# A change to a kernel

A Trainium2 kernel in raw Bass. Each change is traced through the code before it is run; then its result is given, and at the end why.

## The inputs

From the reference program:

~~~python
D_MODEL = 1024
BATCH = 1
SEQ = 256
DEPTH = 2
MIX_WIDTH = 1024
MIX_A = MIX_WIDTH // 2
MIX_B = MIX_WIDTH - MIX_A
MIX_C = MIX_WIDTH // 2
MIX_D = MIX_WIDTH - MIX_C
MLSTM_HEADS = 4
MLSTM_DH = MIX_A // MLSTM_HEADS
MLSTM_CHUNK = 64
LRU_HEADS = 4
LRU_DH = MIX_B // LRU_HEADS
LRU_CONV = 4
LRU_C = 8.0
S5_GROUP = 16
S5_GROUPS = MIX_C // S5_GROUP
S5_STATE = 64
GLA_HEADS = 4
GLA_DK = 64
GLA_DV = MIX_D // GLA_HEADS
GLA_GATE_RANK = 16
GLA_GATE_TEMP = 16.0
GLA_CHUNK = 64
N_EXPERTS = 64
TOP_K = 8
N_GROUPS = 8
TOPK_GROUPS = 4
D_EXPERT = 256
D_SHARED = 256
ROUTED_SCALE = 2.5
MOE_BLOCK = 128
N_EVEN = (DEPTH + 1) // 2
N_ODD = DEPTH // 2
ALPHA = (2.0 * DEPTH) ** 0.25
BETA = (8.0 * DEPTH) ** -0.25
EPS = 1e-5
F32 = jnp.float32
EVEN_SPLITS = [MIX_A, 2 * MIX_A, 3 * MIX_A, 4 * MIX_A, 4 * MIX_A + 2 * MLSTM_HEADS, 4 * MIX_A + 2 * MLSTM_HEADS + MIX_B]
EVEN_IN = 4 * MIX_A + 2 * MLSTM_HEADS + 2 * MIX_B
kernel_name = 'hybrid_mlstm_rglru_s5_gla_moe_deepnorm'
~~~

The reference program's inputs, by name, type and shape:

~~~text
x: float32 [1, 256, 1024]
ln1_w: float32 [2, 1024]
ln1_b: float32 [2, 1024]
ln2_w: float32 [2, 1024]
ln2_b: float32 [2, 1024]
w_out: float32 [2, 1024, 1024]
w_in_even: float32 [1, 1024, 3080]
mlstm_gate_b: float32 [1, 8]
mlstm_norm_w: float32 [1, 512]
lru_conv_w: float32 [1, 4, 512]
lru_conv_b: float32 [1, 512]
lru_wa: float32 [1, 4, 128, 128]
lru_ba: float32 [1, 512]
lru_wx: float32 [1, 4, 128, 128]
lru_bx: float32 [1, 512]
lru_lambda: float32 [1, 512]
w_in_odd: float32 [1, 1024, 2064]
s5_lam_re: float32 [1, 32, 64]
s5_lam_im: float32 [1, 32, 64]
s5_b_re: float32 [1, 32, 64, 16]
s5_b_im: float32 [1, 32, 64, 16]
s5_c_re: float32 [1, 32, 16, 64]
s5_c_im: float32 [1, 32, 16, 64]
s5_d: float32 [1, 512]
s5_log_dt: float32 [1, 32]
s5_glu_w: float32 [1, 512, 512]
s5_glu_b: float32 [1, 512]
gla_gate_w: float32 [1, 16, 256]
gla_gate_b: float32 [1, 256]
gla_norm_w: float32 [1, 512]
router_w: float32 [2, 1024, 64]
router_bias: float32 [2, 64]
exp_w_gate: float32 [2, 64, 1024, 256]
exp_w_up: float32 [2, 64, 1024, 256]
exp_w_down: float32 [2, 64, 256, 1024]
sh_w_gate: float32 [2, 1024, 256]
sh_w_up: float32 [2, 1024, 256]
sh_w_down: float32 [2, 256, 1024]
~~~

## The kernel

This version passes the check below. Parts that the changes do not touch are left out, as marked.

~~~python
import numpy as np
from contextlib import ExitStack
import concourse.bass as bass
from concourse import mybir
F32 = mybir.dt.float32
BF16 = mybir.dt.bfloat16
FR = mybir.dt.float32r
I32 = mybir.dt.int32
ALU = mybir.AluOpType
ACT = mybir.ActivationFunctionType
AX = mybir.AxisListType
P = 128
D = 1024
SEQ = 256
TT = SEQ // P
KC = D // P
NH = 4
DK = 64
LC = 64
NT = 16
NE = 64
NG = 8
TOPK = 8
TOPK_GROUPS = 4
DE = 256
JE = DE // P
CAP = 32
MAX_PASS = P // CAP
NSLOT = 4
OCT = 8
PAIRS = NE // 2
ALPHA = 4.0 ** 0.25
EPS = 1e-5
ROUTED_SCALE = 2.5
EW = KC * DE
BIG = 1e30
class Chain:
    def __init__(self, eng, sem):
        self.eng, self.sem, self.n = eng, sem, 0
    def link(self, ins):
        self.n += 1
        ins.then_inc(self.sem, 1)
        self.eng.wait_ge(self.sem, self.n)
class Banks:
    def __init__(self, tiles, full, done_a, done_d, jobs, fixed, turns=8, turn=0):
        self.tiles, self.full_sem, self.done = tiles, full, {"a": done_a, "d": done_d}
        self.jobs, last, count = {}, {}, {"a": 0, "d": 0}
        for i, (name, reader) in enumerate(jobs):
            b = fixed[name] if name in fixed else turn % turns
            turn += name not in fixed
            if reader:
                count[reader] += 1
            self.jobs[name] = (b, i + 1, reader, count.get(reader, 0), last.get(b))
            last[b] = name
    def tile(self, name):
        return self.tiles[self.jobs[name][0]]
    def full(self, name):
        return self.full_sem, self.jobs[name][1]
    def read(self, name):
        _, _, reader, n, _ = self.jobs[name]
        return self.done[reader], n
    def wait_free(self, pe, name):
        before = self.jobs[name][4]
        if before:
            pe.wait_ge(*self.read(before))
def build(nc, A, out, stages=("mix0", "moe0", "mix1", "moe1")):
    ctx = ExitStack()
    with ctx:
        def next_offset():
            return -(-nc.sbuf_base // 32) * 32
        def sb(name, shape, dt=F32):
            return ctx.enter_context(nc.sbuf_tensor(name, shape, dt))
        def sem(name):
            return ctx.enter_context(nc.semaphore(name))
        def sems(prefix, names):
            return {n: sem(f"{prefix}{n}") for n in names.split()}
        ew = sb("expert_weights", [P, NSLOT, 3 * EW])
# ... lines 78 to 96 left out
        bank = [ctx.enter_context(nc.psum_tensor(f"bank{i}", [P, 512], F32)) for i in range(8)]
# ... lines 98 to 158 left out
        S = sems("s_", "x_loaded x_loaded1 consts dve_chain act_chain pool_chain h_ready alpha_once out_stored "
                 "ln_stats ln_std")
        LN = [sems(f"ln{k}_", "params") for k in range(4)]
        MO = [sems(f"moe{l}_", "router_in tA tD hT_a hT_d rank_next sh_gu sh_silu sh_hidden halves halves_sb scores_psum scores "
# ... lines 163 to 173 left out
            MO[l]["second_part"] = sem(f"moe{l}_second_part")
            MO[l]["last_part"] = sem(f"moe{l}_last_part")
            MO[l]["gu_part"] = sem(f"moe{l}_gu_part")
        ring_in = [sem(f"ring_in{i}") for i in range(2)]
        ring = []
        def ring_add(name, parts):
            ring.append((name, parts))
# ... lines 181 to 206 left out
        def slot_of(name):
            return wring[:, ring_no[name] % 2, :]
# ... lines 209 to 212 left out
        def octet_tokens(l, v, c):
            if v == 0:
                flat = slot_of(f"sh_gu{l}")[:, c * 512:(c + 1) * 512]
            elif c < KC // 2:
                flat = hT[:, 2 * c:2 * c + 2, :].rearrange("p c s -> p (c s)")
            else:
                flat = octet_high[:, c - KC // 2, :]
            return flat.rearrange("p (e t s) -> p e t s", e=OCT, t=TT)
        def ring_free(name):
            l = int(name[-1])
            if name.startswith("sh"):
                return MO[l]["gu_full"], PAIRS - OCT // 2
            if name == LAST_OUT[l]:
                return (M0, M1)[l]["out_full"], 2 * TT
            return (B0, B1)[l].full(LAST_READER[name])
        LAST_OUT = ("out_a0", "out_b1")
        LAST_READER = {"xb0": "xb1", "k0": "k1", "q0": "q1", "v0": "v1", "gb0": "gb1", "o0": "o1", "out_b0": "out3",
                       "u1": "u1", "qk1": "qk1", "v1": "v1", "r1": "r1", "glu1": "gl1", "out_a1": "out3"}
        def ring_load(sp, n):
            if n >= 2:
                sp.wait_ge(*ring_free(ring[n - 2][0]))
            for off, c, w, src in ring[n][1]:
                sp.dma_start(wring[:, n % 2, off:off + c * w].rearrange("p (c w) -> p c w", w=w), src)\
                  .then_inc(ring_in[n % 2], 16)
        def ring_arrived(eng, name):
            n = ring_no[name]
            parts = sum(len(ring[m][1]) for m in range(n + 1) if m % 2 == n % 2)
            eng.wait_ge(ring_in[n % 2], 16 * parts)
        def ew_gu(s, c):
            return ew[:, s, 0:2 * EW].rearrange("p (w c f) -> p w c f", w=2, c=KC)[:, :, c, :]
        def ew_d(s):
            return ew[:, s, 2 * EW:3 * EW].rearrange("p (j n) -> p j n", j=JE)
        stage_no = {st: k for k, st in enumerate(stages)}
        block = ctx.enter_context(nc.Block())
        def wait_h(eng, st, t=TT - 1):
            k = stage_no[st]
            if k == 0:
                eng.wait_ge(S["x_loaded"], 32)
                eng.wait_ge(S["x_loaded1"], 16)
            else:
                eng.wait_ge(S["h_ready"], TT * (k - 1) + t + 1)
        def expert_load(sp, m, l, e, s):
            src_g = A["exp_w_gate"][l, e].rearrange("(p c) f -> p (c f)", c=KC)
            src_u = A["exp_w_up"][l, e].rearrange("(p c) f -> p (c f)", c=KC)
            sp.dma_start(ew[:, s, 0:EW], src_g).then_inc(m["gu_in"][s // 2], 16)
            sp.dma_start(ew[:, s, EW:2 * EW], src_u).then_inc(m["gu_in"][s // 2], 16)
        def expert_chunks(sp, l, e, s, chunks, landed):
            lo, hi = chunks[0] * DE, (chunks[-1] + 1) * DE
            src_g = A["exp_w_gate"][l, e].rearrange("(p c) f -> p (c f)", c=KC)
            src_u = A["exp_w_up"][l, e].rearrange("(p c) f -> p (c f)", c=KC)
            sp.dma_start(ew[:, s, lo:hi], src_g[:, lo:hi]).then_inc(landed, 16)
            sp.dma_start(ew[:, s, EW + lo:EW + hi], src_u[:, lo:hi]).then_inc(landed, 16)
        def down_half(sp, l, e, s, part, landed):
            src = A["exp_w_down"][l, e].rearrange("(p j) n -> p j n", j=JE)
            sp.dma_start(ew_d(s)[:, :, part * 512:(part + 1) * 512], src[:, :, part * 512:(part + 1) * 512])\
              .then_inc(landed, 16)
        def down_src(l, e):
            return A["exp_w_down"][l, e].rearrange("(p j) n -> p (j n)", j=JE)
        def sp_ln_params(sp, k, w, b):
            if k:
                sp.wait_ge(S["h_ready"], TT * k)
            sp.dma_start(lnw[:, :], w.partition_broadcast(P)).then_inc(LN[k]["params"], 16)
            sp.dma_start(lnb[:, :], b.partition_broadcast(P)).then_inc(LN[k]["params"], 16)
# ... lines 276 to 309 left out
        def sp_mix1(sp, npass):
            k = stage_no["mix1"]
            sp.wait_ge(MO[0]["y_parts"], npass * PAIRS)
            sp.dma_start(ws1[:, 6144:9216], A["s5_c"][:, 0:3072]).then_inc(M1["c_in"], 16)
            ring_load(sp, ring_no["u1"])
# ... lines 315 to 333 left out
        def first_load(sp, m, l, s):
            expert_load(sp, m, l, s, s)
            sp.dma_start(ew[:, s, 2 * EW:3 * EW], down_src(l, s)).then_inc(m["d_in"][s // 2], 16)
        LATE_SLOTS = ((2, 3), (3,))
        LN_INPUT = {"mix0": M0["out_full"], "mix1": M1["out_full"], "moe0": MO[0]["acc_full"], "moe1": MO[1]["acc_full"]}
        LAST_PARTS = ((0, 0, D), (1, 0, 512), (1, 512, D))
        def sp_moe(sp, l):
# ... lines 341 to 355 left out
            sp_ln_params(sp, k, A["ln2_w"][l], A["ln2_b"][l])
            def refill(base, it, u):
                sp.wait_ge(m["gu_full"], (base - 1) * 2 + u + 1)
                for s in (2 * u, 2 * u + 1):
                    expert_load(sp, m, l, it * NSLOT + s, s)
                sp.wait_ge(m["y_hi_full"], (base - 1) * 2 + u + 1)
                for s in (2 * u, 2 * u + 1):
                    sp.dma_start(ew[:, s, 2 * EW:3 * EW], down_src(l, it * NSLOT + s)).then_inc(m["d_in"][u], 16)
            def first_refill(ps):
                for part, (chunks, landed) in enumerate(((range(0, 2), m["gu_in"][0]), (range(2, 4), m["second_part"]))):
                    sp.wait_ge(m["gu_part"], 2 * ps + part + 1)
                    for s in range(2):
                        expert_chunks(sp, l, NSLOT + s, s, chunks, landed)
                sp.wait_ge(m["gu_full"], ps * PAIRS + 1)
                for s in range(2):
                    expert_chunks(sp, l, NSLOT + s, s, range(4, KC), m["last_part"])
                sp.wait_ge(m["y_hi_full"], ps * PAIRS + 1)
                for s in range(2):
                    sp.dma_start(ew[:, s, 2 * EW:3 * EW], down_src(l, NSLOT + s)).then_inc(m["d_in"][0], 16)
            def last_refill(ps):
                sp.wait_ge(m["gu_full"], ps * PAIRS + PAIRS - 2)
                for chunks, landed in ((range(0, 4), m["gu_in"][1]), (range(4, KC), m["second_part"])):
                    for s in (2, 3):
                        expert_chunks(sp, l, NE - NSLOT + s, s, chunks, landed)
                sp.wait_ge(m["y_hi_full"], ps * PAIRS + PAIRS - 2)
                for part, landed in enumerate((m["d_in"][1], m["last_part"])):
                    for s in (2, 3):
                        down_half(sp, l, NE - NSLOT + s, s, part, landed)
            def refills(ps):
                first_refill(ps)
                refill(ps * (NE // NSLOT) + 1, 1, 1)
                with sp.Fori(2, NE // NSLOT - 1) as it:
                    for u in range(2):
                        refill(ps * (NE // NSLOT) + it, it, u)
                refill(ps * (NE // NSLOT) + NE // NSLOT - 1, NE // NSLOT - 1, 0)
                last_refill(ps)
            refills(0)
            sp.wait_ge(m["npass"], 1)
            npass = sp.value_load(npass_i[0:1, 0:1], min_val=1, max_val=MAX_PASS)
            with sp.If(npass > 1):
                with sp.Fori(1, npass) as ps:
                    for u in range(2):
                        refill(ps * (NE // NSLOT), 0, u)
                    refills(ps)
            return npass
        def view(off, *shape, base=ws):
            n = int(np.prod(shape))
            v = base[:, off:off + n]
            if len(shape) == 2:
                v = v.rearrange("p (a b) -> p a b", a=shape[0])
            if len(shape) == 3:
                v = v.rearrange("p (a b c) -> p a b c", a=shape[0], b=shape[1])
            return v
        DH = 128
# ... lines 410 to 415 left out
        V = dict(views)
# ... lines 417 to 422 left out
        B0 = Banks(bank, M0["full"], M0["done_a"], M0["done_d"],
# ... lines 424 to 429 left out
                   {"out0": 0, "out1": 1, "out2": 2, "out3": 3, "yT0": 4, "yT1": 5, "G": 4, "gate_sum": 3}, turn=4)
        ws1 = ew[:, :, :].rearrange("p s n -> p (s n)")
        s5_room = ws1
        S5C = SEQ // 4
# ... lines 434 to 442 left out
        W = dict(views)
# ... lines 444 to 468 left out
        def _(sp):
# ... lines 470 to 472 left out
            for st in stages:
# ... lines 474 to 477 left out
                if st.startswith("moe"):
                    npass = sp_moe(sp, int(st[-1]))
            for i, (t, lo, hi) in enumerate(LAST_PARTS):
                sp.wait_ge(S["h_ready"], TT * (len(stages) - 1) + i + 1)
                sp.dma_start(out[0, t * P:(t + 1) * P, lo:hi], h[:, t, lo:hi]).then_inc(S["out_stored"], 16)
            sp.wait_ge(S["out_stored"], 16 * len(LAST_PARTS))
        N_CONSTS = 11
# ... lines 485 to 517 left out
        def pool_mix1(pool, chain):
# ... lines 519 to 525 left out
            for b in range(2):
                part = W["att"].rearrange("p h t s -> p (h t) s")[b * LC:(b + 1) * LC, :, b * LC:(b + 1) * LC]
                nc.gpsimd.affine_select(out=part, in_=part, compare_op=ALU.is_ge, fill=0.0, base=0,
                                        pattern=[[0, NH * TT], [1, LC]], channel_multiplier=-1)\
                         .then_inc(M1["masked"], 1)
                pool.wait_ge(M1["masked"], b + 1)
        def pool_moe(pool, l):
            m = MO[l]
            pool.wait_ge(S["h_ready"], TT * stage_no[f"moe{l}"])
            nc.gpsimd.tensor_copy(alpha_once, alpha[:, :]).then_inc(S["alpha_once"], 1)
            for t in range(TT):
                pool.wait_ge(m["top_parts"], t + 1)
                nc.gpsimd.tensor_tensor(h_low[l][:, t, :, :], h[:, t, :].rearrange("p (q c) -> p c q", c=KC),
                                        h_top[:, t, :, :], ALU.subtract).then_inc(m["low_part"], 1)
# ... lines 540 to 577 left out
        def warm_up(pe, b, count):
            for _ in range(count):
                nc.tensor.matmul(bank[b][:, 0:P], ident[:, :], ident[:, :], start=True, stop=True)
        def keep_clock(pe, b, count):
            for _ in range(count):
                nc.tensor.matmul(bank[b][:, 0:SEQ], ident[:, :], hT[:, 0, :], start=True, stop=True)
        def channel_half(pe, B, w, name, i, a):
            if a == 0:
                B.wait_free(pe, f"{name}{i}")
            for c in range(KC):
                last = nc.tensor.matmul(B.tile(f"{name}{i}")[:, a * SEQ:(a + 1) * SEQ],
                                        w[:, c, (2 * i + a) * P:(2 * i + a + 1) * P], hT[:, c, :],
                                        start=(c == 0), stop=(c == KC - 1))
            return last
        def channel_major(pe, B, w, name, i):
            channel_half(pe, B, w, name, i, 0)
            channel_half(pe, B, w, name, i, 1).then_inc(B.full_sem, 1)
        def token_major(pe, B, w, name, t):
            B.wait_free(pe, f"{name}{t}")
            for c in range(KC):
                last = nc.tensor.matmul(B.tile(f"{name}{t}")[:, :], hT[:, c, t * P:(t + 1) * P], w[:, c, :],
                                        start=(c == 0), stop=(c == KC - 1))
            last.then_inc(B.full_sem, 1)
        def ring_view(name, chunks=KC):
            return slot_of(name).rearrange("p (c n) -> p c n", c=chunks)
        def pe_direct(pe, qs):
            pe.wait_ge(M1["c_in"], 16)
            pe.wait_ge(M1["tables"], 1)
            for q in qs:
                for w in range(2):
                    for j in range(4):
                        out = bank[1][32 * j:32 * j + 32, q * 96:(q + 1) * 96].rearrange("p (k c) -> p k c", k=3)
                        last = nc.tensor.matmul(out, W["bbar"][:, w, 4 * j + q, :], W["cmat"][:, 0:3, w, 4 * j + q, :],
                                                start=(q == 0 and w == 0), stop=(w == 1), skip_group_check=True)
            if 3 in qs:
                last.then_inc(M1["direct"], 1)
        def turned_rows(i):
            return hT[:, 4 * (i % 2):4 * (i % 2) + 4, (i // 2) * P:(i // 2 + 1) * P]
        def u_rows(pe, t):
            for c in range(KC):
                nc.tensor.matmul(B1.tile("u0")[:, t * P:(t + 1) * P], ring_view("u1")[:, c, 0:P], hT[:, c, t * P:(t + 1) * P],
                                 start=(c == 0), stop=(c == KC - 1), skip_group_check=True)
        def low_part(pe, B, t):
            for c in range(KC):
                lo = 32 * (c % 4)
                last = nc.tensor.matmul(B.tile("low")[lo:lo + 32, t * P:(t + 1) * P], wgate[:, c, :],
                                        hT[:, c, t * P:(t + 1) * P], start=(c < 4), stop=(c >= 4), skip_group_check=True)
            return last
        def pe_transposes(pe, B, st):
            for t in range(TT):
# ... lines 628 to 637 left out
                for b in range(2):
                    for c in range(4):
                        last = nc.tensor.transpose(B.tile(f"T{2 * t + b}")[:, c * P:(c + 1) * P],
# ... lines 641 to 646 left out
            for b in range(4):
                pe.wait_ge(*B.read(f"T{b}"))
        def pe_out_first(pe, B, M, l, mixT, part):
            ring_arrived(pe, f"out_{part}{l}")
            w = ring_view(f"out_{part}{l}", 4)
            m0 = 4 * (part == "b")
            for t in range(TT):
                for n in range(2):
# ... lines 655 to 661 left out
                    last.then_inc(B.full_sem, 1)
        def pe_out_last(pe, B, M, l, mixT, part):
            ring_arrived(pe, f"out_{part}{l}")
            w = ring_view(f"out_{part}{l}", 4)
# ... lines 666 to 676 left out
        def pe_mix0(pe):
            B = B0
            quarters = wring[:, 0, :].rearrange("p (a c w) -> p a c w", a=4, c=KC)
            def first_part(i, a):
                for c in range(KC):
                    last = nc.tensor.matmul(B.tile(f"xb{i}")[:, a * SEQ:(a + 1) * SEQ], quarters[:, 2 * i + a, c, :],
                                            hT[:, c, :], start=(c == 0), stop=(c == KC - 1))
                return last
# ... lines 685 to 687 left out
            for c in range(KC):
                lo = 32 * (c % 4)
                last = nc.tensor.matmul(B.tile("gates")[lo:lo + 32, 0:SEQ], wgate[:, c, :], hT[:, c, :],
# ... lines 691 to 695 left out
            for g in range(2):
                last = nc.tensor.matmul(B.tile("gate_sum")[32 * g:32 * g + NH, 0:SEQ], fold8[:, g * NH:(g + 1) * NH],
# ... lines 698 to 703 left out
            nc.tensor.transpose(B.tile("G")[:, 0:P], hslot[:, 0:P], ident[:, :]).then_inc(B.full_sem, 1)
# ... lines 705 to 711 left out
            for i, row in enumerate((0, 5)):
                for t in range(TT):
                    last = nc.tensor.transpose(B.tile("cols")[:, (i * TT + t) * NH:(i * TT + t + 1) * NH],
# ... lines 715 to 718 left out
            for a in range(2):
                for i in range(2):
                    hd = 2 * i + a
                    group = slice(32 * i, 32 * i + NH)
                    last = nc.tensor.matmul(B.tile(f"bc{i}")[:, a * SEQ:(a + 1) * SEQ], sel[group, hd, :],
# ... lines 724 to 728 left out
            for name, w in (("r", wa_v), ("i", wx_v)):
                for i in range(2):
                    B.wait_free(pe, f"{name}{i}")
                    for a in range(2):
                        last = nc.tensor.matmul(B.tile(f"{name}{i}")[:, a * SEQ:(a + 1) * SEQ], w[:, 2 * i + a, :],
# ... lines 734 to 739 left out
            for hd in range(NH):
                B.wait_free(pe, f"S{hd}")
                nc.tensor.matmul(B.tile(f"S{hd}")[:, 0:SEQ], V["kT"][:, hd, 0:P], V["qT"][:, hd, :], start=True, stop=True)
                nc.tensor.matmul(B.tile(f"S{hd}")[:, SEQ:SEQ + P], V["kT"][:, hd, P:SEQ], V["qT"][:, hd, P:SEQ],
# ... lines 744 to 748 left out
            for hd in range(NH):
                B.wait_free(pe, f"N{hd}")
                pe.wait_ge(*B.read(f"S{hd}"))
                acc = B.tile(f"N{hd}")
# ... lines 753 to 762 left out
        def pe_mix1(pe):
            B = B1
# ... lines 765 to 767 left out
            def state_inputs(qs):
                for q in qs:
                    for w in range(2):
                        for r in range(4):
                            for j in range(4):
                                rows = slice(32 * j, 32 * j + 32)
                                last = nc.tensor.matmul(B.tile(f"bu{j}")[:, (2 * q + w) * S5C:(2 * q + w + 1) * S5C],
                                                        W["bt"][rows, 3 - r, w, q, :], phases[rows, q, r, :],
                                                        start=(r == 0), stop=(r == 3))
                                if (q, w, r) == (3, 1, 3):
                                    last.then_inc(B.full_sem, 1)
# ... lines 779 to 790 left out
            for a in range(2):
                last = nc.tensor.matmul(B.tile("ga")[:, a * SEQ:(a + 1) * SEQ], gate_w[:, a * P:(a + 1) * P],
# ... lines 793 to 804 left out
            for q in range(4):
                out = B.tile(f"y{q // 2}")[:, (q % 2) * SEQ:(q % 2 + 1) * SEQ].rearrange("p (r c) -> p r c", r=4)
# ... lines 807 to 810 left out
            for q in range(4):
# ... lines 812 to 814 left out
                out = B.tile(f"y{q // 2}")[:, (q % 2) * SEQ:(q % 2 + 1) * SEQ].rearrange("p (r c) -> p r c", r=4)
# ... lines 816 to 826 left out
            for pr in range(2):
                for t in range(TT):
                    last = nc.tensor.transpose(B.tile("keT")[:, (2 * pr + t) * P:(2 * pr + t + 1) * P],
                                               W["ke"][:, pr, t * P:(t + 1) * P], ident[:, :])
            last.then_inc(B.full_sem, 1)
            for hh in range(2):
                B.wait_free(pe, f"att{hh}")
                for pr in range(2):
                    for t in range(TT):
                        last = nc.tensor.matmul(B.tile(f"att{hh}")[:, (2 * pr + t) * P:(2 * pr + t + 1) * P],
# ... lines 837 to 842 left out
            for c in range(3):
                t, lo = c // 2, (c % 2) * LC
                B.wait_free(pe, f"U{c}")
                for hd in range(NH):
                    last = nc.tensor.matmul(B.tile(f"U{c}")[:, hd * P:(hd + 1) * P],
# ... lines 848 to 854 left out
            for i in range(2):
                B.wait_free(pe, f"gl{i}")
                for a in range(2):
                    for q in range(4):
                        last = nc.tensor.matmul(B.tile(f"gl{i}")[:, a * SEQ:(a + 1) * SEQ],
# ... lines 860 to 864 left out
            for t in range(TT):
                B.wait_free(pe, f"o{t}")
                for hd in range(NH):
                    nc.tensor.matmul(B.tile(f"o{t}")[:, hd * P:(hd + 1) * P], W["att"][:, hd, t, :],
                                     W["v"][:, t, hd * P:(hd + 1) * P], start=(hd == 0), stop=False, skip_group_check=True)
            for t in range(TT):
                for hd in range(NH):
                    for b in range(2):
                        c = 2 * t + b
                        if c > 0:
                            last = nc.tensor.matmul(B.tile(f"o{t}")[b * LC:(b + 1) * LC, hd * P:(hd + 1) * P],
# ... lines 876 to 882 left out
        def pe_head_transposes(pe, B):
            for i in range(2):
                B.wait_free(pe, f"yT{i}")
                for a in range(2):
                    for t in range(TT):
                        last = nc.tensor.transpose(B.tile(f"yT{i}")[:, a * SEQ + t * P:a * SEQ + (t + 1) * P],
                                                   hbuf[:, t, (2 * i + a) * P:(2 * i + a + 1) * P], ident[:, :])
                last.then_inc(B.full_sem, 1)
        def pe_turn_tile(pe, l, t):
            m = MO[l]
            wait_h(pe, f"moe{l}", t)
            for b in range(2):
                for c in range(4):
                    last = nc.tensor.transpose(bank[4 + 2 * t + b][:, c * P:(c + 1) * P],
                                               h[:, t, :].rearrange("p (q c) -> p c q", c=KC)[:, 4 * b + c, :],
                                               ident[:, :])
                last.then_inc(m["tD"] if t else m["tA"], 1)
        def pe_moe(pe, l):
            m = MO[l]
            ring_arrived(pe, f"sh_gu{l}")
            sh = slot_of(f"sh_gu{l}")[:, 0:2 * EW].rearrange("p (w c q j) -> p w c j q", w=2, c=KC, j=JE)
            def shared_up(w, j, lo, hi, chunks=range(KC)):
                for c in chunks:
                    dst = bank[4 + w][:, j * SEQ + lo:j * SEQ + hi]
                    last = nc.tensor.matmul(dst, sh[:, w, c, j, :], hT[:, c, lo:hi], start=(c == 0), stop=(c == KC - 1),
                                            skip_group_check=True)
                return last
# ... lines 910 to 924 left out
            def token_scores():
                pe.wait_ge(m["halves_sb"], 1)
                for t in range(TT):
                    last = nc.tensor.matmul(bank[7][:, t * NE:(t + 1) * NE], sg[:, t * P:(t + 1) * P], fold[:, :],
                                            start=True, stop=True)
                last.then_inc(m["scores_psum"], 1)
# ... lines 931 to 942 left out
            def slot_rows(t):
                return slice(t * 2 * CAP, (t + 1) * 2 * CAP)
            def scatter(par, halves=range(2)):
                for n in halves:
                    for part in (y_top, y_low):
                        for t in range(TT):
                            nc.tensor.matmul(bank[2 * t + n][:, :], onehotT[slot_rows(t), par, :],
                                             part[slot_rows(t), n * 512:(n + 1) * 512], start=False, stop=False,
                                             skip_group_check=True)
            def scatter_last(par):
                pe.wait_ge(m["y_parts"], npass * PAIRS + 1)
                for t in range(TT):
                    for n in range(2):
                        for part in (y_top, y_low):
                            last = nc.tensor.matmul(bank[2 * t + n][:, :], onehotT[slot_rows(t), par, :],
                                                    part[slot_rows(t), n * 512:(n + 1) * 512], start=False,
                                                    stop=(part is y_low), skip_group_check=True)
                        last.then_inc(m["acc_full"], 1)
            def add_alpha_h(t, n):
                nc.tensor.matmul(bank[2 * t + n][:, :], alpha_once, h[:, t, n * 512:(n + 1) * 512],
                                 start=False, stop=False, skip_group_check=True)
            def turn_gates(q, dst):
                nc.tensor.transpose(dst, gated[:, q, :, :, :].rearrange("p t a s -> p (t a s)"), ident[:, :])\
                  .then_inc(m["pt_full"], 1)
            def gather(c, b):
                for t in range(TT):
                    for part in (h_top, h_low[l]):
                        last = nc.tensor.matmul(bank[b][:, t * SEQ:(t + 1) * SEQ], part[:, t, c, :],
                                                onehot[:, t, :, :].rearrange("p e s -> p (e s)"),
                                                start=(part is h_top), stop=(part is h_low[l]))
                last.then_inc(m["gather_hi" if c % 2 else "gather_lo"], 1)
            def shared_down(j, t, n):
                nc.tensor.matmul(bank[2 * t + n][:, :], shid[:, j, t * P:(t + 1) * P], wd[:, j, n * 512:(n + 1) * 512],
                                 start=False, stop=False, skip_group_check=True)
# ... lines 977 to 989 left out
            def octets(ps, it, first=False, last=False):
                for v in range(2):
                    for q in range(OCT // 2):
                        u = q % 2
                        n = ps * PAIRS + it * OCT + v * (OCT // 2) + q
                        g = ps * (NE // NSLOT) + it * 4 + 2 * v + q // 2
                        opening = first and v == 0 and q == 0
                        ending = last and v == 1
                        if opening:
                            pe.wait_ge(m["pt_ready"], n + 2)
                        elif q == 0:
                            pe.wait_ge(m["xg_lo"], n + 4)
                            pe.wait_ge(m["xg_hi"], n + 4)
                        pe.wait_ge(m["gu_in"][u], 64 * g + 64)
                        for c in range(KC):
                            if opening:
                                pe.wait_ge(m["xg_hi" if c % 2 else "xg_lo"], n + c // 2 + 1)
                            if c == 2 and first and v == 0 and q == 2:
                                pe.wait_ge(m["second_part"], 128 * ps + 64)
                            if c == 4 and first and v == 0 and q == 2:
                                pe.wait_ge(m["last_part"], 96 * ps + 64)
                            if c == KC // 2 and ending and q == 3:
                                pe.wait_ge(m["second_part"], 128 * ps + 128)
                            for a in range(2):
                                last_mm = nc.tensor.matmul(
                                    bank[6][a * 2 * CAP:(a + 1) * 2 * CAP, :].rearrange("p (w f) -> p w f", w=2),
                                    octet_tokens(l, v, c)[:, 2 * q + a, :, :].rearrange("p t s -> p (t s)"),
                                    ew_gu(2 * u + a, c), start=(c == 0), stop=(c == KC - 1))
                            if opening and c in (1, 3):
                                last_mm.then_inc(m["gu_part"], 1)
                        last_mm.then_inc(m["gu_full"], 1)
                        pe.wait_ge(m["pt_ready"], n + 2)
                        pe.wait_ge(m["y_parts"], n + 1)
                        scatter(1 - u, (0,) if ending and q == 3 else (0, 1))
                        if not (ending and q == 3):
                            pe.wait_ge(m["gated"], n + 2)
                            turn_gates((q + 1) % 4, bank[7][:, 2 * P:3 * P])
# ... lines 1027 to 1031 left out
                        last_mm.then_inc(m["ht_full"], 1)
                        if ending and q == 3:
                            scatter(1 - u, (1,))
                        if not ending:
# ... lines 1036 to 1038 left out
                        k = v * (OCT // 2) + q
                        if first and k:
                            shared_down((k - 1) // 4, (k - 1) // 2 % 2, (k - 1) % 2)
                        if first and k == OCT - 1:
                            shared_down(1, 1, 1)
                        if last and v == 0:
                            add_alpha_h(q // 2, q % 2)
                        pe.wait_ge(m["ht_ready"], n + 1)
                        pe.wait_ge(m["d_in"][u], 32 * g + 32)
                        for half, b, free, full in ((0, 4, "xg_lo", "y_lo_full"), (1, 5, "xg_hi", "y_hi_full")):
                            if not ending:
                                pe.wait_ge(m[free], n + 5)
                            if ending and q == 3 and half:
                                pe.wait_ge(m["last_part"], 96 * ps + 96)
                            for j in range(JE):
                                for t in range(TT):
                                    for a in range(2):
# ... lines 1056 to 1062 left out
            with pe.Fori(0, npass) as ps:
                pe.wait_ge(m["y_parts"], ps * PAIRS + 1)
                pe.wait_ge(m["gated"], ps * PAIRS + 1)
                turn_gates(0, bank[6][:, 0:P])
                pe.wait_ge(m["sh_silu"], 1)
                for c in range(KC):
                    if c == 2:
                        pe.wait_ge(m["sh_hidden"], 1)
                    if c >= 3:
                        pe.wait_ge(m["xg_lo" if c % 2 else "xg_hi"], ps * PAIRS + (c - 3) // 2 + 1)
                    gather(c, opening_banks[c % 3])
                octets(ps, 0, first=True)
                with pe.Fori(1, NE // (2 * OCT) - 1) as it:
                    octets(ps, it)
# ... lines 1077 to 1079 left out
        def _(pe):
            pe.wait_ge(S["consts"], 1)
            warm_up(pe, 7, 14)
            pe.wait_ge(S["consts"], N_CONSTS)
            for st in stages:
                if st == "mix0":
                    pe_mix0(pe)
                if st == "mix1":
                    pe_mix1(pe)
                if st.startswith("moe"):
                    pe_moe(pe, int(st[-1]))
        def act_copies(act, B, name, dst):
            act.wait_ge(*B.full(name))
            nc.scalar.copy(dst, B.tile(name)[:, :].rearrange("p (a t) -> p a t", a=2)).then_inc(B.done["a"], 1)
        def act_turned(act, B, name):
            i = int(name[1])
            act.wait_ge(*B.full(name))
            nc.scalar.copy(turned_rows(i), B.tile(name)[:, :].rearrange("p (c t) -> p c t", c=4)).then_inc(B.done["a"], 1)
        def act_mix0(act, chain):
            B = B0
            act.wait_ge(*B.full("gates"))
            nc.scalar.copy(sg[:, :], B.tile("gates")[:, 0:SEQ]).then_inc(B.done["a"], 1)
# ... lines 1102 to 1110 left out
            nc.scalar.copy(hslot[:, P:2 * P], B.tile("G")[:, 0:P]).then_inc(B.done["a"], 1)
# ... lines 1112 to 1117 left out
            for name, dst, col in (("r", V["rg"], 20), ("i", V["ig"], 24)):
                for i in range(2):
                    act.wait_ge(*B.full(f"{name}{i}"))
                    for a in range(2):
                        last = nc.scalar.activation(dst[:, 2 * i + a, :], B.tile(f"{name}{i}")[:, a * SEQ:(a + 1) * SEQ],
                                                    ACT.Sigmoid, bias=cols0[:, col + 2 * i + a:col + 2 * i + a + 1])
                    last.then_inc(B.done["a"], 1)
            for t in range(TT):
                act.wait_ge(*B.full(f"v{t}"))
                nc.scalar.copy(V["v1"][:, t, :, 0:DH], B.tile(f"v{t}")[:, :].rearrange("p (h n) -> p h n", h=NH))\
# ... lines 1128 to 1134 left out
            for i in range(2):
                act.wait_ge(*B.full(f"gb{i}"))
                nc.scalar.activation(V["gg"][:, 2 * i:2 * i + 2, :], B.tile(f"gb{i}")[:, :].rearrange("p (a t) -> p a t", a=2),
# ... lines 1138 to 1140 left out
            for t in range(TT):
                act.wait_ge(*B.full(f"o{t}"))
                nc.scalar.activation(V["og"][:, t, :], B.tile(f"o{t}")[:, :], ACT.Sigmoid).then_inc(B.done["a"], 1)
            act_head_norm(act, M0)
            act_copies(act, B, "yT0", V["mixT"][:, 0:2, :])
        def act_s5_params(act):
            act.wait_ge(M1["cols"], 16)
            nc.scalar.activation(prm[:, 0, :], cols1[:, 32:48], ACT.Exp).then_inc(M1["dt"], 1)
            act.wait_ge(M1["ang"], 1)
            nc.scalar.activation(prm[:, 1, :], prm[:, 1, :], ACT.Exp)
            nc.scalar.activation(prm[:, 4, :], prm[:, 3, :], ACT.Sin, scale=0.5)
            nc.scalar.activation(prm[:, 5, :], prm[:, 3, :], ACT.Sin).then_inc(M1["sine"], 1)
        def act_direct(act):
            act.wait_ge(M1["zeros"], 1)
            act.wait_ge(M1["direct"], 2)
            for j in range(4):
                rows = slice(32 * j, 32 * j + 32)
                nc.scalar.copy(W["direct"][rows, :, :, 32 * j:32 * j + 32],
                               bank[1][rows, 0:384].rearrange("p (q k c) -> p q k c", q=4, k=3))
        def act_mix1(act, chain):
            B = B1
# ... lines 1162 to 1164 left out
            nc.scalar.copy(lowT[:, :], B.tile("low")[:, 0:SEQ]).then_inc(B.done["a"], 1)
            for i in range(2):
                act.wait_ge(*B.full(f"u{i}"))
                for a in range(2):
                    last = nc.scalar.copy(W["uT"][:, 2 * i + a, :].rearrange("p (r c) -> p r c", r=4),
                                          B.tile(f"u{i}")[:, a * SEQ:(a + 1) * SEQ].rearrange("p (c r) -> p r c", r=4))
# ... lines 1171 to 1179 left out
            for t in range(TT):
                act.wait_ge(*B.full(f"v{t}"))
                nc.scalar.copy(W["v"][:, t, :], B.tile(f"v{t}")[:, :]).then_inc(B.done["a"], 1)
            act.wait_ge(*B.full("r0"))
            nc.scalar.activation(W["og"][:, 0, :], B.tile("r0")[:, :], ACT.Silu).then_inc(B.done["a"], 1)
            act_copies(act, B, "keT", W["ke_tok"])
            act.wait_ge(M1["zeros"], 2)
            for hh in range(2):
                act.wait_ge(*B.full(f"att{hh}"))
                for b in range(2):
                    lo, hi = b * LC, (b + 1) * LC
                    src = B.tile(f"att{hh}")[lo:hi, :].rearrange("p (r t s) -> p r t s", r=2, t=TT)
# ... lines 1192 to 1197 left out
            nc.scalar.activation(W["og"][:, 1, :], B.tile("r1")[:, :], ACT.Silu).then_inc(B.done["a"], 1)
            for i in range(2):
                act.wait_ge(*B.full(f"gl{i}"))
                for a in range(2):
                    q = 2 * i + a
                    last = nc.scalar.activation(W["uT"][:, q, :], B.tile(f"gl{i}")[:, a * SEQ:(a + 1) * SEQ], ACT.Sigmoid,
# ... lines 1204 to 1208 left out
        def act_head_norm(act, M):
            act.wait_ge(S["consts"], N_CONSTS)
            act.wait_ge(M["hstat"], 1)
            nc.scalar.activation(hrs[:, :, :], hmv[:, :, :, 1], ACT.Sqrt, bias=epsc[:, 0:1]).then_inc(M["hstd"], 1)
        def act_rows(act, l, i):
            m = MO[l]
            act.wait_ge(m["tA"], 1 + i)
            nc.scalar.copy(turned_rows(i), bank[4 + i][:, :].rearrange("p (c t) -> p c t", c=4)).then_inc(m["hT_a"], 1)
        def act_top_part(l, t):
            nc.scalar.copy(h_top[:, t, :, :], h[:, t, :].rearrange("p (q c) -> p c q", c=KC))\
              .then_inc(MO[l]["top_parts"], 1)
        def act_first_tile(act, l):
            act_rows(act, l, 0)
            act_rows(act, l, 1)
            act_top_part(l, 0)
        def act_moe(act, l, chain):
# ... lines 1225 to 1236 left out
            def gathered(v, c, n, b):
                act.wait_ge(m["gather_lo"], n)
                nc.scalar.copy(octet_tokens(l, v, c).rearrange("p e t s -> p t e s"),
                               bank[b][:, :].rearrange("p (t e s) -> p t e s", t=TT, e=OCT)).then_inc(m["xg_lo"], 1)
            def octets(ps, it, last=False):
                for v in range(2):
                    for q in range(OCT // 2):
                        u = q % 2
                        n = ps * PAIRS + it * OCT + v * (OCT // 2) + q
                        act.wait_ge(m["gu_full"], n + 1)
                        nc.scalar.activation(sg[:, :], bank[6][:, 0:DE], ACT.Silu).then_inc(m["silu"], 1)
                        if not (last and v == 1):
                            gathered(1 - v, 2 * q, n + 5, 4)
                        act.wait_ge(m["y_hi_full"], n + 1)
                        nc.scalar.activation(y_top[:, 512:1024], bank[5][:, :], ACT.Copy, scale=slot_gate[:, u:u + 1])\
                          .then_inc(m["y_hi"], 1)
# ... lines 1253 to 1333 left out
        def dve_copies(dve, B, name, dst):
            dve.wait_ge(*B.full(name))
            nc.vector.tensor_copy(dst, B.tile(name)[:, :].rearrange("p (a t) -> p a t", a=2)).then_inc(B.done["d"], 1)
        def dve_turned(dve, B, name):
            i = int(name[1])
            dve.wait_ge(*B.full(name))
            nc.vector.tensor_copy(turned_rows(i), B.tile(name)[:, :].rearrange("p (c t) -> p c t", c=4))\
              .then_inc(B.done["d"], 1)
        def dve_mix0(dve, chain):
            B = B0
# ... lines 1344 to 1348 left out
            nc.vector.tensor_scalar(rows[:, 0, :], B.tile("gate_sum")[0:NH, 0:SEQ], cols0[0:NH, 32:33], None, ALU.add)
            nc.vector.tensor_scalar(rows[:, 1, :], B.tile("gate_sum")[32:32 + NH, 0:SEQ], cols0[32:32 + NH, 33:34], None, ALU.add)\
# ... lines 1351 to 1362 left out
            L = lamb
# ... lines 1364 to 1390 left out
            nc.vector.tensor_copy(gcol[:, :, :, :], B.tile("cols")[:, 0:16].rearrange("p (i t h) -> p i t h", i=2, t=TT))\
              .then_inc(B.done["d"], 1)
            dve.wait_ge(*B.read("cols"))
            for hd in range(NH):
# ... lines 1395 to 1397 left out
                nc.vector.scalar_tensor_tensor(out=argw[:, hd, 0:SEQ], in0=B.tile(name)[:, off:off + SEQ],
                                               scalar=gcol[:, 0, 0, hd:hd + 1], in1=maskc[:, :],
                                               op0=ALU.add, op1=ALU.min)
                last = nc.vector.scalar_tensor_tensor(out=argw[:, hd, SEQ:SEQ + P],
                                                      in0=B.tile(name)[:, off + P:off + SEQ],
# ... lines 1403 to 1411 left out
            for hd in range(NH):
                dve.wait_ge(*B.full(f"S{hd}"))
                dve.wait_ge(M0["expd"], hd + 1)
                nc.vector.scalar_tensor_tensor(out=argw[:, hd, :], in0=B.tile(f"S{hd}")[:, 0:SEQ + P],
# ... lines 1416 to 1432 left out
            for hd in range(NH):
                dve.wait_ge(*B.full(f"N{hd}"))
                acc = B.tile(f"N{hd}")
# ... lines 1436 to 1556 left out
        def dve_mix1(dve, chain):
            B = B1
# ... lines 1559 to 1562 left out
            for a in range(2):
                last = nc.vector.tensor_scalar(W["la"][:, a, :], B.tile("ga")[:, a * SEQ:(a + 1) * SEQ],
# ... lines 1565 to 1581 left out
            for j in range(4):
                bu = B.tile(f"bu{j}")[:, :].rearrange("p (q w c) -> p w q c", q=4, w=2)
# ... lines 1584 to 1601 left out
            k_ps = B.tile("qk1")[:, :].rearrange("p (a t) -> p a t", a=2)
            nc.vector.scalar_tensor_tensor(out=W["qd"], in0=B.tile("qk0")[:, :].rearrange("p (a t) -> p a t", a=2),
# ... lines 1604 to 1608 left out
            for q in range(4):
                last = nc.vector.scalar_tensor_tensor(out=W["gT"][:, q, :], in0=W["uT"][:, q, :], scalar=cols1[:, 48 + q:49 + q],
                                                      in1=B.tile(f"y{q // 2}")[:, (q % 2) * SEQ:(q % 2 + 1) * SEQ],
# ... lines 1612 to 1615 left out
            for c in range(3):
                dve.wait_ge(*B.full(f"U{c}"))
                for hd in range(NH):
                    lo = (hd % 2) * DK
                    new = W["state"][lo:lo + DK, c, hd, :]
                    add = B.tile(f"U{c}")[lo:lo + DK, hd * P:(hd + 1) * P]
# ... lines 1622 to 1636 left out
            for t in range(TT):
                dve.wait_ge(*B.full(f"o{t}"))
                nc.vector.tensor_copy(hbuf[:, t, :], B.tile(f"o{t}")[:, :]).then_inc(B.done["d"], 1)
# ... lines 1640 to 1672 left out
        def shared_hidden(dve, l):
            m = MO[l]
            dve.wait_ge(m["sh_silu"], 1)
            dve.wait_ge(m["sh_gu"], 2)
            nc.vector.tensor_tensor(shid[:, :, :], sh_silu[:, :, :], bank[5][:, :].rearrange("p (j t) -> p j t", j=JE),
                                    ALU.mult).then_inc(m["sh_hidden"], 1)
# ... lines 1679 to 1750 left out
            def select(e):
                nc.vector.tensor_tensor(onehot[:, :, :, :], slots,
                                        rank[:, :, bass.ds(e, OCT)].unsqueeze(3).broadcast_to([P, TT, OCT, CAP]),
                                        ALU.is_equal).then_inc(m["onehot"], 1)
            def weigh(q, e, selected):
                dve.wait_ge(m["onehot"], selected)
                nc.vector.tensor_tensor(gated[:, q, :, :, :], onehot[:, :, 2 * q:2 * q + 2, :],
                                        cw[:, :, bass.ds(e, 2)].unsqueeze(3).broadcast_to([P, TT, 2, CAP]),
                                        ALU.mult).then_inc(m["gated"], 1)
            def turned(par, n, src):
                dve.wait_ge(m["pt_full"], n)
                nc.vector.tensor_reduce(slot_gate[:, par:par + 1], src, AX.X, ALU.add)
                nc.vector.tensor_scalar(onehotT[:, par, :], src, 0.0, None, ALU.not_equal).then_inc(m["pt_ready"], 1)
            def gathered(v, c, n, b):
                dve.wait_ge(m["gather_hi"], n)
                nc.vector.tensor_copy(octet_tokens(l, v, c).rearrange("p e t s -> p t e s"),
                                      bank[b][:, :].rearrange("p (t e s) -> p t e s", t=TT, e=OCT))\
                  .then_inc(m["xg_hi"], 1)
            def next_pass(ps):
                nc.vector.tensor_scalar(rank[:, :, :], rank[:, :, :], float(CAP), None, ALU.subtract)\
                  .then_inc(m["rank_next"], 1)
                nc.vector.memset(shid[:, :, :], 0.0)
                nc.vector.memset(alpha_once, 0.0)
                dve.wait_ge(m["rank_next"], ps + 1)
                select(0)
                weigh(0, 0, (ps + 1) * (NE // OCT) + 1)
# ... lines 1777 to 1840 left out
_INS = ["x", "ln1_w", "ln1_b", "ln2_w", "ln2_b", "w_out", "w_in_even", "w_in_odd", "mlstm_norm_w", "gla_norm_w",
        "lru_wa", "lru_wx", "s5_glu_w", "gla_gate_w", "router_w", "router_bias",
        "exp_w_gate", "exp_w_up", "exp_w_down", "sh_w_gate", "sh_w_up", "sh_w_down"]
STAGES = ("mix0", "moe0", "mix1", "moe1")
def packed(inputs):
    def chans(a):
        a = np.asarray(a)
        return a.reshape(-1, P).T
# ... lines 1849 to 1864 left out
    def by_state(re, im):
        m = np.zeros((P, 2, NT, 32), np.float32)
        for w, a in enumerate((re, im)):
            a = a.reshape(NT, 2, 64, 16)
            for g in range(2):
                m[g * 64:(g + 1) * 64, w, :, g * 16:(g + 1) * 16] = a[:, g].transpose(1, 0, 2)
        return m[:, :, order]
# ... lines 1872 to 1884 left out
def kernel(**inputs):
# ... lines 1886 to 1891 left out
    for name, a in given.items():
        arrays[f"in_{name}"] = a
        A[name] = nc.dram_tensor(f"in_{name}", a.shape, mybir.dt.from_np(a.dtype), kind="ExternalInput").ap()
    for name, width in (("s5_rows", P), ("s5_b", 4096), ("s5_c", 6144)):
        A[name] = nc.dram_tensor(name, (P, width), F32, kind="Internal").ap()
    out = nc.dram_tensor("out_0", (1, SEQ, D), F32, kind="ExternalOutput").ap()
# ... lines 1898 to 1901 left out
~~~

## The check

Each version is built for the chip and then run in the instruction-level simulator with its race detector on. The run must end, and the outputs must be finite and agree with the reference within bounds. A version can fail by a data race, a semaphore race, a deadlock, NaN or inf, wrong values, a read of memory that it has not written, or a refusal by the build. The simulator fills memory that was never written with NaN and refuses most reads of bytes that still belong to an earlier tile.

## Change 1, to the kernel above

~~~diff
--- before.py
+++ after.py
@@ -361,17 +361,17 @@
                 sp.wait_ge(m["y_hi_full"], (base - 1) * 2 + u + 1)
                 for s in (2 * u, 2 * u + 1):
                     sp.dma_start(ew[:, s, 2 * EW:3 * EW], down_src(l, it * NSLOT + s)).then_inc(m["d_in"][u], 16)
-            def first_refill(ps):
-                for part, (chunks, landed) in enumerate(((range(0, 2), m["gu_in"][0]), (range(2, 4), m["second_part"]))):
-                    sp.wait_ge(m["gu_part"], 2 * ps + part + 1)
-                    for s in range(2):
-                        expert_chunks(sp, l, NSLOT + s, s, chunks, landed)
-                sp.wait_ge(m["gu_full"], ps * PAIRS + 1)
-                for s in range(2):
-                    expert_chunks(sp, l, NSLOT + s, s, range(4, KC), m["last_part"])
-                sp.wait_ge(m["y_hi_full"], ps * PAIRS + 1)
-                for s in range(2):
-                    sp.dma_start(ew[:, s, 2 * EW:3 * EW], down_src(l, NSLOT + s)).then_inc(m["d_in"][0], 16)
+            def early_refill(ps, pair):
+                u = pair % 2
+                sp.wait_ge(m["gu_part"], 2 * ps + u + 1)
+                for s in (2 * u, 2 * u + 1):
+                    expert_chunks(sp, l, NSLOT + s, s, range(0, 4), m["gu_in"][u])
+                sp.wait_ge(m["gu_full"], ps * PAIRS + u + 1)
+                for s in (2 * u, 2 * u + 1):
+                    expert_chunks(sp, l, NSLOT + s, s, range(4, KC), m["last_part" if u else "second_part"])
+                sp.wait_ge(m["y_hi_full"], ps * PAIRS + u + 1)
+                for s in (2 * u, 2 * u + 1):
+                    sp.dma_start(ew[:, s, 2 * EW:3 * EW], down_src(l, NSLOT + s)).then_inc(m["d_in"][u], 16)
             def last_refill(ps):
                 sp.wait_ge(m["gu_full"], ps * PAIRS + PAIRS - 2)
                 for chunks, landed in ((range(0, 4), m["gu_in"][1]), (range(4, KC), m["second_part"])):
@@ -382,8 +382,8 @@
                     for s in (2, 3):
                         down_half(sp, l, NE - NSLOT + s, s, part, landed)
             def refills(ps):
-                first_refill(ps)
-                refill(ps * (NE // NSLOT) + 1, 1, 1)
+                for pair in (2, 3):
+                    early_refill(ps, pair)
                 with sp.Fori(2, NE // NSLOT - 1) as it:
                     for u in range(2):
                         refill(ps * (NE // NSLOT) + it, it, u)
@@ -1004,9 +1004,9 @@
                         for c in range(KC):
                             if opening:
                                 pe.wait_ge(m["xg_hi" if c % 2 else "xg_lo"], n + c // 2 + 1)
-                            if c == 2 and first and v == 0 and q == 2:
+                            if c == KC // 2 and first and v == 0 and q == 2:
                                 pe.wait_ge(m["second_part"], 128 * ps + 64)
-                            if c == 4 and first and v == 0 and q == 2:
+                            if c == KC // 2 and first and v == 0 and q == 3:
                                 pe.wait_ge(m["last_part"], 96 * ps + 64)
                             if c == KC // 2 and ending and q == 3:
                                 pe.wait_ge(m["second_part"], 128 * ps + 128)
@@ -1015,7 +1015,7 @@
                                     bank[6][a * 2 * CAP:(a + 1) * 2 * CAP, :].rearrange("p (w f) -> p w f", w=2),
                                     octet_tokens(l, v, c)[:, 2 * q + a, :, :].rearrange("p t s -> p (t s)"),
                                     ew_gu(2 * u + a, c), start=(c == 0), stop=(c == KC - 1))
-                            if opening and c in (1, 3):
+                            if first and v == 0 and q < 2 and c == KC // 2 - 1:
                                 last_mm.then_inc(m["gu_part"], 1)
                         last_mm.then_inc(m["gu_full"], 1)
                         pe.wait_ge(m["pt_ready"], n + 2)
~~~

### Trace

**Step 1. Hunks in order.**
- Hunk 1: `first_refill(ps)` becomes `early_refill(ps, pair)`. It touches `ew` slots 0..3 and `gu_part`, `gu_full`, `y_hi_full`, `gu_in[u]`, `second_part`, `last_part`, `d_in[u]`.
- Hunk 2: `refills` calls `early_refill` for pairs 2 and 3. The call `refill(ps * (NE // NSLOT) + 1, 1, 1)` is gone.
- Hunk 3: PE waits `second_part` at c=4 of q=2 and `last_part` at c=4 of q=3.
- Hunk 4: PE increments `gu_part` at c=3 of q=0 and of q=1, where it was c=1 and c=3 of q=0.

**Step 2. Slots and experts.** Pair 2 gives u=0, slots (0, 1), experts `NSLOT + s` = 4, 5. Pair 3 gives u=1, slots (2, 3), experts 6, 7. PE reads `ew_gu(2 * u + a, c)` with u = q % 2, so q=2 uses slots 0, 1 and q=3 uses slots 2, 3. The removed `refill(..., 1, 1)` loaded `it * NSLOT + s` = 4+2, 4+3, the same experts 6, 7 into the same slots. The assignment agrees.

**Step 3. Byte ranges.** `expert_chunks` with `range(0, 4)` gives lo=0, hi=1024, and with `range(4, KC)` lo=1024, hi=2048=EW. It writes `ew[:, s, lo:hi]` and `ew[:, s, EW + lo:EW + hi]`. `ew_gu` reads chunk c at c*256 in both the gate and up parts. The two calls cover every chunk once, and the source slice uses the same columns in the `(p c) f` layout. No gap and no overlap.

**Step 4. May chunks 0..3 be overwritten while PE still reads them?** SP waits `gu_part` >= 2*ps+u+1. At ps=0, pair 2 needs 1 and pair 3 needs 2. The first increment rides on `last_mm` of q=0, c=3, a=1; the second on q=1, c=3, a=1. The Trainium skill's TensorE page states that MATMULs start and complete in program order, so the a=0 matmul and chunks 0..2 are finished as well. When the first increment fires, slots 0 and 1 are past chunk 3; when the second fires, slots 2 and 3 are. The matmuls of c=4..7 read columns from 1024 up, disjoint from the write. At ps=1 the values are 3 and 4, and PE adds exactly two per pass because `octets(ps, 0, first=True)` runs once a pass and v=0, q<2 occurs twice. The read-before-write order is held by the increment placed after both a iterations.

**Step 5. Chunks 4..7 and the down weights.** SP waits `gu_full` >= ps*32+u+1: 1 for pair 2, 2 for pair 3. `gu_full` rises on the final matmul of each q, so q=u has finished. The down part waits `y_hi_full` >= ps*32+u+1. The removed call used (base-1)*2+u+1 with base = 16*ps+1, u=1, which is 32*ps+2, the same thresholds. The increment of `y_hi_full` lies in left-out lines that no hunk alters. Its value for these slots is unchanged.

**Step 6. Does PE see pair 2 landed before reading?** At ps=0, q=2: g = 0+0+1 = 1, so the wait is `gu_in[0]` >= 128. The initial pair gives 64, the first four chunks of pair 2 give 2 slots × 2 DMAs × 16 = 64, in total 128. All are needed for the full count. Chunks 4..7 are on `second_part`: 64 increments, awaited as `128 * ps + 64` at c=4, before the first matmul of chunk 4. Chunks 2 and 3, formerly on `second_part`, now belong to the `gu_in[0]` transfer, so dropping the c=2 wait leaves nothing uncovered.

**Step 7. Pair 3.** At q=3, g = 1 and the wait is `gu_in[1]` >= 128: 64 from the initial pair 1 and 64 from chunks 0..3. Chunks 4..7 add 64 to `last_part`, awaited at c=4 of q=3 as `96 * ps + 64`. The string `"last_part" if u else "second_part"` picks `last_part` for u=1, matching the PE line. The down parts add 32 to `d_in[1]`, and PE waits 32*1+32 = 64 there, as it should.

**Step 8. Totals per pass.** `second_part`: 64 from pair 2 and 64 from `last_refill`, which is 128, fitting `128 * ps + 128`. `last_part`: 64 from pair 3 plus two down halves of 16, which is 96, fitting `96 * ps + 96`. `gu_in[0]` and `gu_in[1]` each get 16 loads of 64 = 1024 per pass, fitting 64*g with g rising by 16. For ps=1, q=3, `last_part` must reach 160 = 96+64. The arithmetic carries over.

**Step 9. Can a later DMA fill a count for an earlier one?** The DMA page warns that two DMAs in flight on one semaphore can do this. After pair 2's chunks, the next user of `gu_in[0]` is `refill` with it=2, u=0, behind `gu_full` >= 3, so q=2 has already passed its wait at 128. After pair 3's chunks, the next `gu_in[1]` user is behind `gu_full` >= 4, after q=3. Before pair 3's chunks, PE had waited `gu_in[1]` >= 64 in q=1 ahead of the `gu_part` increment. `last_refill` posts on `second_part` and `last_part` only after `gu_full` >= 30, long after both 64-waits. In the next pass, pair 2's `second_part` post comes after q=0 of that pass, after PE passed the 128-wait of the last q. `last_part` is likewise awaited at 96 before that. Each threshold can be met by one set of increments only.

**Step 10. Deadlock through SP's serial order?** SP issues pair 2 chunks 0..3 after q=0 c=3, chunks 4..7 after q=0's gate/up, then blocks on `y_hi_full` >= 1. That needs q=0's down product, whose weights are initial loads, `d_in[0]` >= 32. PE then goes through q=1 on initial slots 2, 3 and raises `gu_part` to 2 without needing pair 3. SP next waits `gu_part` 2, `gu_full` 2, `y_hi_full` 2, all produced by q=0 and q=1. PE at q=2 needs `gu_in[0]`, `second_part` and `d_in[0]` 64, all issued before SP turns to pair 3. PE at q=3 needs pair 3, issued once q=1 is done. No wait points backwards, on pass 0 or later, where `refill(ps * (NE // NSLOT), 0, u)` for both u precedes `refills(ps)`.

**Step 11. Middle and last trips.** The loop it=2..14 uses base it: at it=8, u=1 the wait is 16, and pair 17 loads into slots 2, 3 last read by pair 15, whose count is 16. The last trip, it=15 u=0 with threshold 29, and `last_refill` at 30 are untouched. No pair is skipped between 3 and 4.

**Step 12. Same-instruction increments and legality.** The c=3 matmul carries `gu_part` and the c=7 matmul carries `gu_full`; these are different instructions. No other increment is printed on the c=3 one. Pair 2's DMA slices for chunks 0..3 widen from 512 to 1024 contiguous columns and pair 3's narrow from 2048 to 1024, legal and with no new memory.

**Step 13. Left-out lines.** Parts of `sp_moe` (initial loads, `LATE_SLOTS`) and of `octets` are not printed. Printed users of `gu_part`, `second_part` and `last_part` are all consistent.

**Step 14. Weighing.** No fault was found. The riskiest new access is the early write of chunks 0..3 into slots 2 and 3 while q=1 is still reading chunks 4..7. It is closed by `if first and v == 0 and q < 2 and c == KC // 2 - 1:` together with the `gu_part` wait at 2*ps+u+1. The matching new read, chunks 4..7 of q=3, is closed by the `last_part` wait. The forecast is that the version passes.

Verdict before the run: it passes the check (chance of passing: 95 in 100).

### Result

The version passed the check.

## Why change 1 passed

A near version failed with a semaphore race:

~~~text
SemaphoreRace: PE (I-1529) waits for semaphore $243 moe0_second_part >= 64, which can be met by SP (I-129) (incremented it to 16), SP (I-130) (incremented it to 32), SP (I-131) (incremented it to 48), SP (I-132) (incremented it to 64) and also by SP (I-142) (incremented it to 80), SP (I-143) (incremented it to 96), SP (I-144) (incremented it to 112), SP (I-145) (incremented it to 128): on hardware the wait may pass after either.
~~~

From that version to this one:

~~~diff
--- before.py
+++ after.py
@@ -369,5 +369,5 @@
                 sp.wait_ge(m["gu_full"], ps * PAIRS + u + 1)
                 for s in (2 * u, 2 * u + 1):
-                    expert_chunks(sp, l, NSLOT + s, s, range(4, KC), m["second_part"])
+                    expert_chunks(sp, l, NSLOT + s, s, range(4, KC), m["last_part" if u else "second_part"])
                 sp.wait_ge(m["y_hi_full"], ps * PAIRS + u + 1)
                 for s in (2 * u, 2 * u + 1):
@@ -1005,8 +1005,10 @@
                             if opening:
                                 pe.wait_ge(m["xg_hi" if c % 2 else "xg_lo"], n + c // 2 + 1)
-                            if c == KC // 2 and first and v == 0 and q >= 2:
-                                pe.wait_ge(m["second_part"], 192 * ps + 64 * (q - 1))
+                            if c == KC // 2 and first and v == 0 and q == 2:
+                                pe.wait_ge(m["second_part"], 128 * ps + 64)
+                            if c == KC // 2 and first and v == 0 and q == 3:
+                                pe.wait_ge(m["last_part"], 96 * ps + 64)
                             if c == KC // 2 and ending and q == 3:
-                                pe.wait_ge(m["second_part"], 192 * ps + 192)
+                                pe.wait_ge(m["second_part"], 128 * ps + 128)
                             for a in range(2):
                                 last_mm = nc.tensor.matmul(
@@ -1048,5 +1050,5 @@
                                 pe.wait_ge(m[free], n + 5)
                             if ending and q == 3 and half:
-                                pe.wait_ge(m["last_part"], 32 * ps + 32)
+                                pe.wait_ge(m["last_part"], 96 * ps + 96)
                             for j in range(JE):
                                 for t in range(TT):
~~~

The weakest place is PE's wait for chunks 4..7 of pair 2, `pe.wait_ge(m["second_part"], 128 * ps + 64)` at q=2. The pair 3 chunks need only `gu_part` 2, `gu_full` 2 and, earlier in SP's order, `y_hi_full` 1, all produced by q=0 and q=1, so SP may issue them before that wait has passed.

The near version posted both pairs through `m["second_part"]`. The message shows the result: the wait for 64 can be met by SP I-129 to I-132, and also by I-142 to I-145, which carry it to 128. The message does not name the pairs, but SP posts on this semaphore in program order, so the first 64 are the four DMAs for chunks 4..7 of pair 2 and the next 64 are those of pair 3.

The deciding rule is in the DMA page and the message. Two DMAs in flight on one semaphore can fill each other's count, so 64 would not prove that pair 2 landed.

Here `m["last_part" if u else "second_part"]` sends pair 3 to `last_part`, awaited at q=3. The next posts on either semaphore come from `last_refill`, behind `gu_full` >= `ps * PAIRS + PAIRS - 2`, 30 at ps=0. By then both 64-waits are past.

The overwrite side is held by the `gu_part` increment at c=3 of q=0 and q=1. TensorE matmuls complete in program order, so chunks 0..3 of that slot pair have been read. The simulator pass does not establish chip behaviour; a chip run is not run.

The trace in hindsight. The forecast was right. Step 9 decided it: it asked whether a later DMA could fill an earlier count and closed this for `gu_in`, `second_part` and `last_part`. Step 7 supplied the choice of semaphore that the near version lacked. Recounted: 64 for each half of a pair's chunks, 128 and 96 per pass, 1024 on each `gu_in`, thresholds 29 and 30 at the end. Steps 6 and 7 take the initial 64 on each `gu_in` from lines left out, and Step 5 relies on the left-out increment of `y_hi_full`; the result settles both doubts for the simulated run.

To carry over. When a refill is split into parts with their own completion semaphores, check for each wait whether the next DMA group on that semaphore is ordered neither after the wait nor after the increments that the wait counts. If it is ordered after neither, the count does not show which group landed.
